# Normalised FFN and attention/Fourier mixer layers with split-precision Strassen matmuls

A Trainium2 kernel in Tile, and a series of changes to it. Each change is traced through the code, then its result is given.

The kernel alternates feed-forward and mixer stages over a 512 by 1024 activation `x` held in SBUF, and forms most products by Strassen combinations of high and low fp32r parts. `Stream` fetches weight granules up to `depth` items ahead, `Item.prep` splits each into `whi` and `wlo` on ScalarE and VectorE, and TensorE accumulates into banks of tag `ps` (eight buffers). Intermediate tiles share 23 slots of tag `k`; in the mixer the raw weight granules take these slots too, through `mix_raw`. Semaphores and slot waits are generated from tile accesses, and `tc.manual_schedule` blocks hold the named engines, mostly VectorE and ScalarE, to the order of the code.

## The inputs

The reference program's inputs, by name, type and shape:

~~~text
x: float32 [1, 512, 1024]
ffn1_norm: float32 [2, 1024]
ffn1_w_in: float32 [2, 1024, 5632]
ffn1_w_out: float32 [2, 2816, 1024]
mix_norm: float32 [2, 1024]
mix_w_in: float32 [2, 1024, 4096]
mix_gate_bias: float32 [2, 2, 1024]
na_rpb: float32 [2, 8, 15, 31]
na_w_out: float32 [2, 512, 1024]
f_w_out: float32 [2, 512, 1024]
mix_w_o: float32 [2, 1024, 1024]
ffn2_norm: float32 [2, 1024]
ffn2_w_in: float32 [2, 1024, 5632]
ffn2_w_out: float32 [2, 2816, 1024]
final_norm: float32 [1024]
~~~

## The kernel

This version passes the check below. Parts that the changes do not touch are left out, as marked.

~~~python
from contextlib import ExitStack, nullcontext
import numpy as np
import concourse.bass as bass
import concourse.tile as tile
from concourse import mybir
from concourse._compat import with_exitstack
F32 = mybir.dt.float32
F32R = mybir.dt.float32r
BF16 = mybir.dt.bfloat16
I32 = mybir.dt.int32
AF = mybir.ActivationFunctionType
ALU = mybir.AluOpType
AX = mybir.AxisListType
P = 128
D = 1024
T = 512
L = 2
DT = D // P
TB = T // P
FF = 2816
FT = FF // P
ROWS, GW, CB = 8, 64, 8
NH, DH = 8, 64
EPS = 1e-6
NEG = -1.0e30
WARM = 9
AHEAD = 2
ORDER = (1, 5, 2, 6, 7, 3, 4)
FETCH = 8
BAND = (0, 1, 3, 4)
NB = 5
CHUNK = (((0, 1, 10), (2, 3, 4, 5), (6, 7, 8, 9)), ((11, 12, 13), (14, 15, 16, 17), (18, 19, 20, 21)))
PLACE = {f: (h, c, i) for h in range(2) for c in range(3) for i, f in enumerate(CHUNK[h][c])}
def _granules():
    names, at = [], {}
    def put(*key):
        at[key] = len(names)
        names.append(key)
# ... lines 39 to 73 left out
GRAN, GRAN_AT = _granules()
# ... lines 75 to 77 left out
):
    nc = tc.nc
    V, S, G, PE = nc.vector, nc.scalar, nc.gpsimd, nc.tensor
    cp = ctx.enter_context(tc.tile_pool(name="cp", bufs=1))
    sp = ctx.enter_context(tc.tile_pool(name="sp", bufs=1))
    np_ = ctx.enter_context(tc.tile_pool(name="np", bufs=1))
    wp = ctx.enter_context(tc.tile_pool(name="wp", bufs=1))
    kp = ctx.enter_context(tc.tile_pool(name="kp", bufs=1))
    pp = ctx.enter_context(tc.tile_pool(name="pp", bufs=8, space=bass.MemoryType.PSUM))
    dp = ctx.enter_context(tc.tile_pool(name="dp", bufs=2, space=bass.MemoryType.DRAM))
    uid = [0]
    def nm(s):
        uid[0] += 1
        return f"{s}_{uid[0]}"
    def slot(dt=F32, s="k", shape=(4, 256)):
        return kp.tile([P, *shape], dt, tag="k", name=nm(s), bufs=23)
    def hilo(s):
        t = slot(F32R, s, (2, T))
        return t[:, 0, :], t[:, 1, :]
    def bank(s="ps"):
        return pp.tile([P, T], F32, tag="ps", name=nm(s))
    def pair(s="ps"):
        return [bank(s), bank(s)]
    x = cp.tile([P, TB, D], F32, tag="x", name="x")
    gn = cp.tile([P, 6 * DT], F32, tag="gn", name="gn")
    idents = cp.tile([P, 2, P], F32, tag="ident", name="ident")
    ident, mirror = idents[:, 0, :], idents[:, 1, :]
    ones = cp.tile([P, 1], F32, tag="ones", name="ones")
# ... lines 106 to 113 left out
        def __init__(self, key, n=1024, plus=None):
            self.key, self.n, self.plus, self.t = key, n, plus, None
# ... lines 116 to 123 left out
    class Item:
        def __init__(self, raw, add=None, neg=False, stage=0, parts=1, pieces=1, then=None):
            self.raw, self.add, self.neg, self.stage, self.parts = raw, add, neg, stage, parts
            self.pieces, self.then = pieces, then
# ... lines 128 to 135 left out
        def prep(self, nxt):
            n = self.raw.n
            hi = wp.tile([P, 1024], F32R, tag="whi", name=nm("whi"), bufs=3)[:, 0:n]
            lo = wp.tile([P, 1024], F32R, tag="wlo", name=nm("wlo"), bufs=3)[:, 0:n]
            t = self.raw.t
            self.summed()
            if self.neg:
                S.activation(hi, t, AF.Copy, scale=-1.0)
                self.last = V.scalar_tensor_tensor(lo, t, -1.0, hi.bitcast(F32), ALU.mult, ALU.subtract)
            else:
                for c in range(0, n, n // self.parts):
                    cs = slice(c, c + n // self.parts)
                    S.activation(hi[:, cs], t[:, cs], AF.Copy)
                    if nxt:
                        nxt.summed()
                    self.last = V.tensor_tensor(lo[:, cs], t[:, cs], hi[:, cs].bitcast(F32), ALU.subtract)
            if self.then:
                G.dma_start(out=t, in_=wst[GRAN_AT[self.then]][:, 0:n], accum_op=ALU.add)
            self.out = (hi, lo)
    def stage_items():
        items, st = [], 0
        def add(*a, **k):
            items.append(Item(*a, stage=st, **k))
        def strassen(s, name, idx, sizes, order, dma=False, behind=None):
            def key(q, g):
                return (s, name(q), idx, g) if g < 2 else (s, "h" + q, idx, 0)
# ... lines 162 to 184 left out
        def out_sizes(c):
            return (1024, 512) if c == 0 else (1024, 1024)
# ... lines 187 to 216 left out
    class Stream:
# ... lines 218 to 227 left out
        def prep(self, to):
            n = len(self.items)
            while self.prepped < min(to, n) and self.items[self.prepped].stage <= self.stage:
                self.fetch(self.prepped + self.depth)
                ahead = self.items[self.prepped + 1 : min(self.prepped + 2, self.loaded)]
                self.items[self.prepped].prep(ahead[0] if ahead else None)
                self.prepped += 1
        def enter(self, stage):
            self.stage = stage
            self.fetch(self.prepped + self.depth)
        def finish_stage(self):
            self.prep(len(self.items))
        def next(self, ahead=AHEAD):
            self.prep(self.pos + 1 + ahead)
            it = self.items[self.pos]
            self.pos += 1
            return it.out
# ... lines 245 to 257 left out
    def small(s, n=8):
        return sp.tile([P, 8], F32, tag=s, name=nm(s), bufs=2)[:, 0:n]
# ... lines 260 to 268 left out
    class Norm:
# ... lines 270 to 278 left out
        def squares(self, i, j, bs=(0, 1)):
            for tb in [2 * j + b for b in bs]:
                junk = sp.tile([P, T], BF16, tag="junk", name=nm("junk"), bufs=2)
                k = 4 * i + tb
                S.activation(junk, x[:, tb, i * T : (i + 1) * T], AF.Square, accum_out=self.ssq[:, k : k + 1])
        def tiles(self, i):
            if self.h[i] is None:
                self.h[i] = np_.tile([P, 4, T], F32R, tag="xh", name=nm("xh"), bufs=2)
                self.l[i] = np_.tile([P, 4, T], F32R, tag="xl", name=nm("xl"), bufs=2)
# ... lines 288 to 295 left out
        def later(self, *quads):
            self.due += quads
        def settle(self):
            while self.due:
                self.quad(*self.due.pop(0))
        def quad(self, i, j):
            self.quad_high(i, j)()
        def quad_high(self, i, j):
            self.tiles(i)
            js = slice(j * 256, (j + 1) * 256)
            hq, lq = self.h[i][:, :, js], self.l[i][:, :, js]
            raw = self.raw[i, j] = slot(F32, "xr")
            for k2 in range(2):
                tr = bank("tr").rearrange("p (a b) -> p a b", a=2)
                for k in range(2):
                    d = (4 * i + 2 * k2 + k) * P
                    for b in range(2):
                        PE.transpose(tr[:, k, b * P : (b + 1) * P], x[:, 2 * j + b, d : d + P], ident)
                for k in range(2):
                    kt = 2 * k2 + k
                    S.activation(raw[:, kt, :], tr[:, k, :], AF.Copy, scale=self.gain(4 * i + kt))
            S.activation(hq, raw, AF.Copy)
            return lambda: V.tensor_tensor(lq, raw, hq.bitcast(F32), ALU.subtract)
        def gain(self, kt):
            c = self.idx * DT + kt
            return gn[:, c : c + 1]
# ... lines 322 to 338 left out
        def inverses(self, a):
# ... lines 340 to 342 left out
            V.tensor_tensor(ms, self.ssq[:, a : a + 2], self.ssq[:, 4 + a : 6 + a], ALU.add)
            yield
            V.tensor_scalar(ms, ms, 1.0 / D, EPS, ALU.mult, ALU.add)
            S.activation(q, ms, AF.Sqrt)
            yield
            V.reciprocal(r, q)
            yield
            V.tensor_tensor(t, r, r, ALU.mult)
            yield
            V.scalar_tensor_tensor(t, t, -0.5, ms, ALU.mult, ALU.mult)
            yield
            V.scalar_tensor_tensor(r, t, 1.5, r, ALU.add, ALU.mult)
            yield
        def rstd(self):
            ms = small("ms", 4)
            with tc.high_priority():
                V.tensor_tensor(ms, self.ssq[:, 0:4], self.ssq[:, 4:8], ALU.add)
                V.tensor_scalar(ms, ms, 1.0 / D, EPS, ALU.mult, ALU.add)
                self.r = rsqrt(ms, 4)
            if self.mix:
                return
            self.rh, self.r2 = small("rh", 4), small("r2", 4)
            V.tensor_single_scalar(self.rh, self.r, 0.5, ALU.mult)
            V.tensor_tensor(self.r2, self.r, self.r, ALU.mult)
        def flip(self):
            pc = bank()
            PE.matmul(pc[:, 0:2], mirror, self.r[:, 3:1:-1], start=True, stop=True)
            self.rflip = small("rflip", 2)
            V.tensor_copy(self.rflip, pc[:, 0:2])
        def spread(self, R):
            row = dp.tile([T], F32, tag="row", name=nm("row"))
            dst = bass.AP(tensor=row.tensor, offset=row.offset, ap=[[1, P], [P, 4]])
            G.dma_start(out=dst, in_=self.r)
            src = bass.AP(tensor=row.tensor, offset=row.offset, ap=[[0, P], [1, T]])
            G.dma_start(out=R, in_=src)
    def late_low(parts, again=False):
# ... lines 379 to 381 left out
        for ps, lh, _, _, rl, _, stop in parts:
            PE.matmul(ps, lh, rl, start=False, stop=stop, skip_group_check=again)
    def product(ps, acts, kts, start, stop=True, again=False, hook=None, by_block=False, ahead=AHEAD):
        h, l, off = acts
        n = (len(kts) + 1) // 2
        def granule(i, w, b):
            res = []
            for k, kt in enumerate(kts[2 * i : 2 * i + 2]):
                c, z = slice(off + b * P, off + (b + 1) * P), slice(k * T, (k + 1) * T)
                res.append((
                    ps[b], h[:, kt, c], l[:, kt, c], w[0][:, z], w[1][:, z], start and i + k == 0,
                    stop and 2 * i + k == len(kts) - 1,
                ))
            return res
        if by_block:
            w = [ws.next() for _ in range(n)]
            for b in range(2):
                for i in range(n):
                    late_low(granule(i, w[i], b), again)
            return
        for i in range(n):
            w = ws.next(AHEAD if i < n - 1 else ahead)
            if i < n - 1:
                late_low(granule(i, w, 0) + granule(i, w, 1), again)
            else:
                late_low(granule(i, w, 0), again)
                late_low(granule(i, w, 1), again)
            if hook and i == 0:
                hook()
    def product_T(ps, acts, start):
        h, l, off = acts
        c = slice(off, off + 256)
        wh, wl = ws.next()
        for part in range(2):
            for m in range(2):
# ... lines 417 to 425 left out
    def combo(dst, in0, in1, op, s):
        V.tensor_tensor(dst, in0, in1, op)
        return parts(dst, s)
    def parts(src, s):
        h, l = slot(F32R, s + "h"), slot(F32R, s + "l")
        split(h, l, src)
        return h, l, 0
    K4 = list(range(4))
    def snap(ps):
        t = slot(F32, "sn", (2, T))
        for b in range(2):
            S.activation(t[:, b, :], ps[b], AF.Copy)
        return t
    def less(ps, t):
        for b in range(2):
            res = V.tensor_tensor(t[:, b, :], ps[b], t[:, b, :], ALU.subtract)
        return res
    def combos(norm, t4):
        norm.tiles(0)
        norm.tiles(1)
        raw, hx, lx = norm.raw, norm.h, norm.l
        acts = {1: (hx[0], lx[0], 0), 2: (hx[1], lx[1], 0), 3: (hx[1], lx[1], 256)}
        if t4:
            acts[4] = (*t4, 0)
        def combine(m):
            p, a, b, op = {
                5: ((0, 0), (0, 0), (0, 1), ALU.subtract),
                7: ((0, 1), (0, 1), (1, 1), ALU.subtract),
                6: ((0, 0), (1, 1), (0, 0), ALU.add),
                4: ((1, 0), (1, 0), (0, 0), ALU.subtract),
            }[m]
            V.tensor_tensor(raw[p], raw[a], raw[b], op)
            yield
            if m != 4 or not t4:
                acts[m] = (slot(F32R, f"t{m}h"), slot(F32R, f"t{m}l"), 0)
            h, l, _ = acts[m]
            S.activation(h, raw[p], AF.Copy)
            yield
            V.tensor_tensor(l, raw[p], h.bitcast(F32), ALU.subtract)
            yield
        return acts, combine
    def stage_ffn(norm, nxt, late):
        hx, lx = norm.h, norm.l
        at = {}
        def at_tile(h, j, c):
            if (h, j, c) not in at:
                at[h, j, c] = slot(F32, "at")
            return at[h, j, c]
        def to_at(a, j, f0, n):
            for q in range(0, n, 2):
                tr = bank("tr").rearrange("p (a b) -> p a b", a=2)
                for k in range(2):
                    for b in range(2):
                        PE.transpose(tr[:, k, b * P : (b + 1) * P], a[:, b, (q + k) * P : (q + k + 1) * P], ident)
                places = [PLACE[f0 + q + k] for k in range(2)]
                h, c, i = places[0]
                if places[1] == (h, c, i + 1):
                    S.activation(at_tile(h, j, c)[:, i : i + 2, :], tr, AF.Copy)
                else:
                    for k, (h, c, i) in enumerate(places):
                        S.activation(at_tile(h, j, c)[:, i, :], tr[:, k, :], AF.Copy)
        raw = norm.raw
        first = norm.idx == 0
        t4 = (hx[0][:, :, 256:512], lx[0][:, :, 256:512])
        pcl = [pair("cl"), pair("cl")] if first else None
        def plain(kt, w, kk, js):
            wh, wl = w
# ... lines 493 to 500 left out
        acts, steps_of = combos(norm, t4)
        def combine(m):
            for _ in steps_of(m):
                pass
        if first:
            for g in range(2):
                w = ws.next()
                for kk in range(2):
                    plain(2 * g + kk, w, kk, (0, 1))
            w2 = [ws.next(), ws.next()]
            for js in ((1,), (0,)):
                for g in range(2):
                    for kk in range(2):
                        plain(4 + 2 * g + kk, w2[g], kk, js)
            with tc.manual_schedule(engines={mybir.EngineType.DVE, mybir.EngineType.Activation}):
                b11, b12, b21, b22 = raw[0, 0], raw[0, 1], raw[1, 0], raw[1, 1]
                V.tensor_tensor(b11, b11, b12, ALU.subtract)
                V.tensor_tensor(b12, b12, b22, ALU.subtract)
                acts[5] = parts(b11, "t1")
                norm.squares(0, 0)
                norm.squares(1, 0)
# ... lines 522 to 524 left out
                acts[6] = parts(b22, "t2")
                ws.prep(ws.pos + 3)
                norm.squares(0, 1)
                norm.squares(1, 1)
# ... lines 529 to 542 left out
        def settle_at():
            while late_at:
                to_at(*late_at.pop(0))
# ... lines 546 to 556 left out
        def part(h, j, c):
            return at[h, j, c][:, 0 : len(CHUNK[0][c]), :]
# ... lines 559 to 563 left out
        def comb(dst, in0, in1, op):
            V.tensor_tensor(dst, in0, in1, op)
            return dst
        def update(ps, i, j, sign, bs=(0, 1)):
            for b in bs:
                v = x[:, 2 * j + b, i * T : (i + 1) * T]
                V.scalar_tensor_tensor(v, ps[b], 0.25 * sign, v, ALU.mult, ALU.add)
        steps = []
        for c in range(3):
            steps.append((1, c, lambda c=c: part(0, 0, c)))
# ... lines 574 to 583 left out
        def make(i):
            if i < len(steps) and i not in made:
                m, c, f = steps[i]
                made[i] = hl(f(), c, f"c{m}")
        def two(settle):
# ... lines 589 to 595 left out
            return pa, pb, s1, snap(pb)
        def second(s1):
            pc = pair("C")
            product(pc, acts[2], K4, True)
            less(pc, s1)
# ... lines 601 to 607 left out
        def half_times(g, r, u, to, j):
            V.tensor_tensor(to, u, r, ALU.mult)
            V.tensor_tensor(at_tile(0, j, 0)[:, 0:2, :], g, to, ALU.mult)
        def first_block():
# ... lines 612 to 616 left out
            def less_T(ps, t):
                V.tensor_tensor(t, ps.rearrange("p (m t) -> p m t", m=2), t, ALU.subtract)
            pa, ha = pair("A"), bank("hA")
            product(pa, acts[1], K4, True)
            combine(5)
            s1 = snap(pa)
            if len(norm.due) == 2:
                norm.quad(*norm.due.pop(0))
            product_T(ha, acts[1], True)
            h1 = snap_T(ha)
            pb, hb = pair("B"), bank("hB")
            product(pb, acts[5], K4, True)
            combine(6)
            sb = snap(pb)
            norm.settle()
            product_T(hb, acts[5], True)
# ... lines 633 to 636 left out
            s2 = snap(pa)
            combine(7)
            product_T(ha, acts[6], False)
            h2 = snap_T(ha)
# ... lines 641 to 645 left out
            less_T(hc, h1)
            combine(4)
            z1 = gate(s1, 0)
            r1 = half_gate(h1, 0)
# ... lines 650 to 652 left out
            less_T(ha, hsb)
            product(pb, acts[3], K4, False, again=True)
            less(pb, s2)
            z2 = gate(s2, 1)
            times(z2, [sb[:, 0, :], sb[:, 1, :]], 1)
# ... lines 658 to 666 left out
        if not first:
            R = slot(F32, "R", (2, T))[:, 0, :]
            first_block()
        for jb in range(0 if first else 1, NB):
            f0 = 2 + 4 * jb
            if first and jb == 0:
                with tc.manual_schedule(engines={mybir.EngineType.DVE, mybir.EngineType.Activation}):
                    pa = pair("A")
                    product(pa, acts[1], K4, True)
# ... lines 676 to 678 left out
                    s1 = snap(pa)
                    second(s1)
                    pb = pair("B")
                    product(pb, acts[5], K4, True)
                    sb = snap(pb)
                    norm.rstd()
            else:
                pa, pb, s1, sb = two(jb)
                settle_at()
            product(pa, acts[6], K4, False, again=True)
            s2 = snap(pa)
            settle_at()
            if jb or not first:
                second(s1)
            else:
                plain_out()
            z1 = gate(s1, 0)
            product(pa, acts[7], K4, False, again=True)
            less(pa, sb)
            product(pb, acts[3], K4, False, again=True)
            less(pb, s2)
            z2 = gate(s2, 1)
            times(z2, [sb[:, 0, :], sb[:, 1, :]], 1)
# ... lines 702 to 704 left out
            product(pa, acts[4], K4, False, again=True)
            times(z1, pa, 0)
            late_at += [(z2, 1, f0, 4), (z1, 0, f0, 4)]
        if late:
            tc.keep_in_program_order(S.activation(small("sq", 1), ones, AF.Sqrt))
        ps = {}
        for i, (m, c, _) in enumerate(steps):
            make(i)
            if i:
                make(i + 1)
            key = {6: 1, 4: 7}.get(m, m)
            if key not in ps:
                ps[key] = pair(f"o{key}")
            if m == 4 and c == 0 and nxt.mix:
                make(i + 2)
                ws.finish_stage()
                swap_pools(1)
            product(
                ps[key], made.pop(i), list(range(len(CHUNK[0][c]))), c == 0 and m in (1, 2, 3, 5, 7), c == 2,
                m in (4, 6), by_block=late and i == len(steps) - 1,
            )
            if i == 0:
                settle_at()
            if m == 4 and c == 0 and not late:
                with tc.manual_schedule(engines={mybir.EngineType.DVE, mybir.EngineType.Activation}):
                    make(i + 2)
                    nxt.quad(1, 1)
                    if nxt.mix:
                        nxt.low01 = nxt.quad_high(0, 1)
                    else:
                        nxt.quad(0, 1)
            make(i + 2)
            if i == 6 and not late:
                nxt.quad(0, 0)
            if m == 4 and c == 1:
                update(ps[1], 1, 0, 1)
            if m == 4 and c == 0 and late:
                gf[0] = slot(F32, "gf", (D,))
                nc.sync.dma_start(out=gf[0], in_=bass.AP(tensor=gfin.tensor, offset=gfin.offset, ap=[[0, P], [1, D]]))
            if c < 2:
                continue
            if m == 1:
                update(ps[1], 0, 0, -1)
            elif m == 2:
                update(ps[2], 0, 0, 1)
                nxt.squares(0, 0)
            elif m == 5:
                update(ps[5], 0, 1, 1)
                update(ps[5], 1, 1, -1)
            elif m == 6:
                update(ps[1], 1, 1, 1)
            elif m == 7:
                update(ps[7], 1, 1, 1)
                nxt.squares(1, 1)
                update(ps[1], 0, 1, -1)
            elif m == 3:
                update(ps[3], 0, 1, 1)
                nxt.squares(0, 1)
                if late:
                    make(i + 3)
            elif late:
                with (
                    tc.issue_after(ws.items[-1].last.ins),
                    tc.manual_schedule(engines={mybir.EngineType.DVE, mybir.EngineType.Activation}),
                ):
                    ready = nxt.inverses(2)
                    next(ready)
                    gained(2, 0)
                    next(ready)
                    gained(2, 1)
                    for _ in ready:
# ... lines 776 to 779 left out
                    root = [nxt.inverse(b, *nxt.terms(b)) for b in range(2)]
                    next(root[0])
                    gained(3, 0)
                    gained(3, 1)
                    scaled(nxt, 3)
                    update(ps[7], 1, 0, 1, (1,))
                    nxt.squares(1, 0, (1,))
                    next(root[1])
                    next(root[0])
                    gained(0, 0)
                    next(root[0])
                    gained(0, 1)
                    scaled(nxt, 0)
                    next(root[1])
                    next(root[1])
                    whole(nxt, 1, 0)
                    whole(nxt, 1, 1)
# ... lines 797 to 802 left out
    def half(tb, i=None):
        c = slice(0, D) if i is None else slice(i * T, (i + 1) * T)
        return ob[tb][:, c], x[:, tb, c], gf[0][:, c], out[:, tb, c]
    def gained(tb, i):
        if tb not in ob:
            ob[tb] = slot(F32, "o", (D,))
        o_, v, g, _ = half(tb, i)
# ... lines 810 to 814 left out
    def whole(norm, tb, i):
        if tb not in ob:
            ob[tb] = slot(F32, "o", (D,))
        o_, v, g, to = half(tb, i)
        V.scalar_tensor_tensor(o_, v, norm.inv[tb], g, ALU.mult, ALU.mult)
        nc.sync.dma_start(out=to, in_=o_)
    def stage_mixer(l, norm, nxt):
        mp = mix_pool[0]
        mir = mp.tile([P, P], F32R, tag="mir", name=nm("mir"), bufs=1)
        def tmp(dt=F32, s="x"):
            return mp.tile([P, T], dt, tag="tmp", name=nm(s), bufs=8)
        ch = mp.tile([P, 2, 2, P], F32R, tag="ch", name=nm("ch"), bufs=1)
        R = mp.tile([P, T], F32, tag="R", name=nm("R"), bufs=1)
# ... lines 828 to 831 left out
        def constants():
            for _ in range(2):
                dfs.append(hilo("dft"))
            rt = slot(F32, "rot", (2, T))
            for hl in range(2):
                for c in range(2):
                    tc.keep_in_program_order(G.dma_start(out=dfs[c][hl], in_=dft[hl, c]))
                src = bass.AP(tensor=rot.tensor, offset=rot.offset + hl * T, ap=[[0, P], [1, T]])
                rots.append(rt[:, hl, :])
                tc.keep_in_program_order(G.dma_start(out=rots[hl], in_=src))
        def proj_T(scale):
            ps = bank()
            wh, wl = ws.next()
            for kt in range(DT):
                c = slice(kt * P, (kt + 1) * P)
                mm3(ps, wh[:, c], wl[:, c], *xs[kt], kt == 0, kt == DT - 1)
            def out():
                t = tmp(s="q")
                V.tensor_tensor(t, ps, R, ALU.mult)
                hi, lo = hilo("q")
                if scale is None:
                    S.activation(hi, t, AF.Copy)
                else:
                    S.activation(hi, t, AF.Copy, scale=scale)
                def rest():
                    if scale is None:
                        V.tensor_tensor(lo, t, hi.bitcast(F32), ALU.subtract)
                    else:
                        V.scalar_tensor_tensor(lo, t, scale, hi.bitcast(F32), ALU.mult, ALU.subtract)
                    return hi, lo
                return rest
            return out
        def proj_UV():
            acts, combine = combos(norm, None)
            ws.depth = 8
            with tc.manual_schedule(engines={mybir.EngineType.DVE, mybir.EngineType.Activation}):
                steps = {m: combine(m) for m in (5, 6, 7, 4)}
                def step(m, n=1):
                    for _ in range(n):
                        next(steps[m])
                step(5)
                pa = pair("A")
                product(pa, acts[1], K4, True, hook=lambda: step(5, 2))
                norm.rstd()
                norm.spread(R)
                ws.prep(ws.pos + 3)
                low10 = norm.quad_high(*norm.due.pop(0))
                s1 = snap(pa)
                norm.low01()
                def second():
                    low10()
                    step(6, 2)
                pb = pair("B")
                product(pb, acts[5], K4, True, hook=second)
                sb = snap(pb)
                step(6)
                q0 = proj_T(DH**-0.5)
                step(7, 2)
                product(pa, acts[6], K4, False, again=True, hook=lambda: step(7))
                s2 = snap(pa)
                k0 = proj_T(None)
                step(4, 2)
                q0 = q0()
                step(4)
                pc = pair("C")
                product(pc, acts[2], K4, True)
                q[0] = q0()
                q1 = proj_T(DH**-0.5)
                k0 = k0()
                less(pc, s1)
                k[0] = k0()
                norm.flip()
                product(pa, acts[7], K4, False, again=True)
                q1 = q1()
                constants()
                less(pa, sb)
                q[1] = q1()
                product(pb, acts[3], K4, False, again=True)
            ws.depth = FETCH
            less(pb, s2)
            uh, ul = slot(F32R, "uh", (2, T)), slot(F32R, "ul", (2, T))
            split(uh, ul, s2)
            vt = [None] * 4
            def v_out(c, src):
                t = vt[c] = slot(F32R, "v", (2, T))
                split(t[:, 0, :], t[:, 1, :], src, norm.r[:, c : c + 1])
            for b in range(2):
                v_out(2 + b, sb[:, b, :])
            product(pa, acts[4], K4, False, again=True)
            us = []
            S.activation(mir, mirror, AF.Copy)
            for c in range(2):
                pm = bank()
                PE.matmul(pm, mir, uh[:, 1 - c, :], start=True, stop=False)
                PE.matmul(pm, mir, ul[:, 1 - c, :], start=False, stop=True)
                t = tmp(s="uf")
                S.activation(t, pm, AF.Copy, scale=norm.rflip[:, c : c + 1])
                both = []
                for op in (ALU.add, ALU.subtract):
# ... lines 931 to 940 left out
        def four_pos(g):
            ps = bank()
            gs = slice(g * P, (g + 1) * P)
            for par in range(2):
                cs = slice(par * 256, (par + 1) * 256)
                for c in range(2):
                    uh, ul = u[c][par]
                    dh, dl = dfs[c]
                    mm3(ps[:, cs], uh[:, gs], ul[:, gs], dh[:, cs], dl[:, cs], c == 0, c == 1)
            m1, m2, b_ = tmp(s="m1"), tmp(s="m2"), tmp(s="bt")
            V.tensor_tensor(m1, ps, rots[0], ALU.mult)
            V.tensor_tensor(m2, ps, rots[1], ALU.mult)
            V.tensor_tensor(b_[:, 0:256], m1[:, 0:256], m2[:, 256:512], ALU.add)
            V.tensor_tensor(b_[:, 256:512], m1[:, 256:512], m2[:, 0:256], ALU.subtract)
            hi, lo = hilo("b")
            split(hi, lo, b_)
            bt.append((hi, lo))
        def four_ch(g):
            bh, bl = bt[g]
            p1, p2 = bank(), bank()
            mm3(p1[:, 0:258], ch[:, 0, 0, :], ch[:, 0, 1, :], bh[:, 0:258], bl[:, 0:258], True, True)
            mm3(p2[:, 0:256], ch[:, 1, 0, :], ch[:, 1, 1, :], bh[:, 256:512], bl[:, 256:512], True, True)
            qs = tmp(s="fq")
            V.memset(qs[:, 0:1], 0.0)
            S.activation(qs[:, 1:256], p2[:, 1:256], AF.Copy)
            y = tmp(s="fy")
            V.tensor_tensor(y[:, 0:256], p1[:, 0:256], qs[:, 0:256], ALU.subtract)
            V.tensor_copy(y[:, 256:257], p1[:, 256:257])
            V.tensor_tensor(y[:, 511:256:-1], p1[:, 1:256], qs[:, 1:256], ALU.add)
            hi, lo = hilo("y")
            yv = y.rearrange("p (r b c) -> p b r c", r=8, b=8)
            hv = hi.rearrange("p (b r c) -> p b r c", b=8, r=8)
            S.activation(hv, yv, AF.Copy)
            V.tensor_tensor(lo.rearrange("p (b r c) -> p b r c", b=8, r=8), yv, hv.bitcast(F32), ALU.subtract)
            yf.append((hi, lo))
        o, q, k, bms = [], {}, {}, {}
        def proj_q(hp):
            q[hp] = proj_T(DH**-0.5)()()
        def proj_k(hp):
            k[hp] = proj_T(None)()()
        def bias_for(hp):
            bms[hp] = []
            for e in range(2):
                res = mp.tile([P, 3, 256], F32, tag="bm", name=nm("bm"), bufs=4)
                nc.sync.dma_start(out=res, in_=bias_in[(l * NH + 2 * hp + e)])
                bms[hp].append(res)
# ... lines 987 to 1001 left out
        def att_probs(i, ps):
            hp, pr = divmod(i, 2)
            s_ = [tmp(s="s"), tmp(s="s")]
            nmx = sp.tile([P, 4], F32, tag="nmx", name=nm("nmx"), bufs=4)
            sm = sp.tile([P, 4], F32, tag="sm", name=nm("sm"), bufs=4)
            rs = sp.tile([P, 4], F32, tag="rs", name=nm("rs"), bufs=4)
# ... lines 1008 to 1056 left out
        def att_outs(hp):
            o.append(hilo("o"))
            for i in (2 * hp, 2 * hp + 1):
                att_out(i, pt_.pop(i))
        def att_next(hp):
            if hp:
                for i in (2 * hp - 2, 2 * hp - 1):
                    pt_[i] = att_trans(sc.pop(i))
            if hp < 4:
                ps = [att_scores(i) for i in (2 * hp, 2 * hp + 1)]
                for i, p in zip((2 * hp, 2 * hp + 1), ps):
                    sc[i] = att_probs(i, p)
# ... lines 1069 to 1077 left out
        def fill(src, to, i, w=None):
            w = w or [ws.next(), ws.next()]
            for tb in range(TB):
                if tb % 2 == 0:
                    to[i, tb // 2] = slot(F32, "fs", (2, T))
                ps = rows_of(src, tb, w)
                S.activation(to[i, tb // 2][:, tb % 2, :], ps, AF.Copy)
                yield
        def gate_block(i, bias, acts, after):
            r = norm.r
            def arg(src, which, j):
                t = src if src is not None else slot(F32, "ga", (2, T))
                for b in range(2):
                    c = 2 * j + b
# ... lines 1092 to 1097 left out
            def gated(t, y):
                V.scalar_tensor_tensor(y, t, 1.0, y, ALU.add, ALU.mult)
# ... lines 1100 to 1104 left out
            def with_f(t, j):
                gated(t, fs[i, j])
                both(j)
# ... lines 1108 to 1114 left out
            for m in ORDER:
# ... lines 1116 to 1119 left out
                elif m == 5:
                    pb = pair("B")
                    product(pb, acts[5], K4, True)
                    sb = snap(pb)
                elif m == 6:
                    product(pa, acts[6], K4, False, again=True)
                    with tc.manual_schedule(engines={mybir.EngineType.Activation}):
                        s2 = snap(pa)
                        with_n(arg(s1, 0, 0), 0)
# ... lines 1129 to 1136 left out
                elif m == 3:
                    product(pb, acts[3], K4, False, again=True)
                    less(pb, s2)
                    with_n(arg(s2, 0, 1), 1)
                else:
                    product(pa, acts[4], K4, False, again=True)
                    with_f(arg(None, 1, 0), 0)
                if m in after:
                    after[m]()
            return ga if (i, 0) not in ns else [fs[i, 0], fs[i, 1]]
        def merge(i, ga, w, j):
            for b in range(2):
# ... lines 1149 to 1152 left out
        mq = {}
        def to_channels(i, ga, j):
            mq[i, j] = slot(F32, "mq")
            for q in range(2):
                tr = bank("tr").rearrange("p (a b) -> p a b", a=2)
                for k in range(2):
                    for b in range(2):
                        d = (2 * q + k) * P
                        PE.transpose(tr[:, k, b * P : (b + 1) * P], ga[j][:, b, d : d + P], ident)
                S.activation(mq[i, j][:, 2 * q : 2 * q + 2, :], tr, AF.Copy)
        u, vt = proj_UV()
        bias_for(0)
        vs = []
        for s in range(3):
            t = slot(F32R, "vs", (2, T))
            nc.sync.dma_start(out=t[0:64].bitcast(F32), in_=vt[s][64:128].bitcast(F32))
            nc.sync.dma_start(out=t[64:128].bitcast(F32), in_=vt[s + 1][0:64].bitcast(F32))
            vs.append(t)
        vch = {i: (t[:, 0, :], t[:, 1, :]) for i, t in ((0, vt[0]), (1, vs[0]), (2, vt[1]), (3, vs[1]), (4, vt[2]), (5, vs[2]), (6, vt[3]))}
        def f_rows():
            for i in range(2):
                yield from fill(yf, fs, i)
        f_fill = f_rows()
        def f_some(n):
            for _ in range(n):
                next(f_fill)
        proj_k(1)
        proj_q(2)
        for g in range(4):
            four_pos(g)
        att_next(0)
        bias_for(1)
        proj_k(2)
        for g in range(4):
            four_ch(g)
        proj_q(3)
        att_next(1)
        bias_for(2)
        att_outs(0)
        proj_k(3)
        f_some(1)
        att_next(2)
        bias_for(3)
        f_some(2)
        att_outs(1)
        f_some(1)
        B = {(i, j): [z[i].bitcast(F32)[:, :, j * 256 : (j + 1) * 256] for z in (hx, lx)] for i in range(2) for j in range(2)}
        def minus(p, q, s):
            t = [slot(F32, s), slot(F32, s)]
            for z in range(2):
                V.tensor_tensor(t[z], p[z], q[z], ALU.subtract)
                yield t
            V.tensor_tensor(t[0], t[0], t[1], ALU.add)
            yield t
        att_next(3)
        f_some(2)
        att_outs(2)
        f_some(1)
        first = minus(B[0, 0], B[0, 1], "t1")
        next(first)
        att_next(4)
        swap_pools(0)
        f_some(1)
        next(first)
        att_outs(3)
        t12, _ = next(first)
        ws.prep(ws.pos + 2)
        bias = []
        for which in range(2):
            b_ = slot(F32, "gb", (D,))
            src = bass.AP(tensor=gbias.tensor, offset=gbias.offset + (2 * l + which) * D, ap=[[0, P], [1, D]])
            nc.sync.dma_start(out=b_, in_=src)
            bias.append(b_)
        acts = {1: (hx[0], lx[0], 0), 2: (hx[1], lx[1], 0), 3: (hx[1], lx[1], 256), 4: (hx[0], lx[0], 256)}
        def high(src, s):
            h = slot(F32R, s + "h")
            S.activation(h, src, AF.Copy)
            return h
        def low(h, src, s):
            l_ = slot(F32R, s + "l")
            V.tensor_tensor(l_, src, h.bitcast(F32), ALU.subtract)
            return h, l_, 0
        with tc.manual_schedule(engines={mybir.EngineType.DVE, mybir.EngineType.Activation}):
            h1 = high(t12, "t1")
            ws.prep(ws.pos + 3)
            third = minus(B[0, 1], B[1, 1], "t3")
            next(third)
            acts[5] = low(h1, t12, "t1")
            for z in B[1, 1]:
                V.tensor_tensor(t12, t12, z, ALU.add)
            h2 = high(t12, "t2")
            next(third)
            acts[6] = low(h2, t12, "t2")
            w = [ws.next(), ws.next()]
        for _ in fill(o, ns, 0, w):
            pass
        def behind_weights():
            return tc.issue_after(ws.items[ws.prepped - 1].last.ins)
        def third_parts():
            with behind_weights():
                t3, _ = next(third)
                h3 = high(t3, "t3")
                acts[7] = low(h3, t3, "t3")
        def fourth():
            with behind_weights():
                V.tensor_tensor(t12, B[1, 0][0], t12, ALU.subtract)
                V.tensor_tensor(t12, t12, B[1, 0][1], ALU.add)
                split(hx[0][:, :, 256:512], lx[0][:, :, 256:512], t12)
        ga0 = gate_block(0, bias, acts, {1: third_parts, 6: fourth})
        ga1 = gate_block(1, bias, acts, {5: lambda: to_channels(0, ga0, 1), 2: lambda: to_channels(0, ga0, 0)})
        m00, m01 = mq[0, 0], mq[0, 1]
        a1 = parts(m00, "m1")
        a5 = combo(m00, m00, m01, ALU.subtract, "m5")
        w = [ws.next(), ws.next()]
        merge(1, ga1, w, 1)
        merge(1, ga1, w, 0)
        pa = pair("wA")
        product(pa, a1, K4, True, hook=lambda: to_channels(1, ga1, 1))
        put(pa, 0, 0, -1)
        m11 = mq[1, 1]
# ... lines 1273 to 1275 left out
        a2 = parts(m10, "m2")
        pb = pair("wB")
        product(pb, a5, K4, True)
        put(pb, 1, 1, -1)
        V.tensor_tensor(m01, m01, m11, ALU.subtract)
        a7 = parts(m01, "m7")
        a3 = parts(m11, "m3")
        pc = pair("wC")
        product(pc, a2, K4, True)
        with tc.manual_schedule(engines={mybir.EngineType.PE}):
            with tc.manual_schedule(engines={mybir.EngineType.DVE}):
                put(pc, 0, 0, 1, (0,))
                product(pa, a6, K4, False, again=True, ahead=1)
# ... lines 1289 to 1294 left out
            nxt.squares(1, 1)
            nxt.quad(0, 0)
            product(pb, a3, K4, False, again=True)
        put(pb, 0, 1, 1)
        nxt.squares(0, 1)
        product(pa, a4, K4, False, again=True, hook=lambda: nxt.quad(0, 1))
        put(pa, 1, 0, 1)
        nxt.squares(1, 0)
# ... lines 1303 to 1309 left out
    def ffn_raw(n):
        return scope_pool[0].tile([P, 1024], F32, tag="raw", name=nm("raw"), bufs=9)[:, 0:n]
    def mix_raw(n):
        return slot(F32, "raw", (1024,))
    scope_pool = [None]
    def swap_pools(kind, fetch=True):
        if scope[0]:
            scope[0].close()
        scope[0] = ExitStack()
        name = nm("stage")
        scope_pool[0] = scope[0].enter_context(tc.tile_pool(name=name, bufs=1, reuse_waits="tile"))
        if kind:
            mix_pool[0] = scope_pool[0]
            raw_pool[0] = mix_raw
        else:
            raw_pool[0] = ffn_raw
        if fetch:
            ws.enter(ws.stage + 1)
    S.dma_start(out=gn, in_=gains)
    swap_pools(0, False)
# ... lines 1330 to 1351 left out
def _units(w):
    k, m = w.shape
    return w.reshape(k // P, P, m // P, P).transpose(2, 0, 1, 3)
def _qk_granules(w_in):
    a = _units(w_in[:, 0:1024]).reshape(2, 4, DT, P, P).transpose(1, 0, 2, 3, 4).reshape(8, DT, P, P)
    return a.transpose(0, 2, 1, 3).reshape(8, P, DT * P)
def _wide(w, kts, c0):
    return np.concatenate([w[k * P : (k + 1) * P, c0 : c0 + T] for k in kts], axis=1)
# ... lines 1360 to 1405 left out
def _round12(a):
    b = np.ascontiguousarray(a, np.float32).view(np.uint32).astype(np.uint64)
    b = (b + 0x7FF + ((b >> 12) & 1)) & ~np.uint64(0xFFF)
    return b.astype(np.uint32).view(np.float32)
# ... lines 1410 to 1422 left out
def _constants():
# ... lines 1424 to 1431 left out
    rot = np.stack([np.tile(np.cos(phi), 2), np.tile(np.sin(phi), 2)]).astype(np.float32)
# ... lines 1433 to 1440 left out
def kernel(**inputs):
# ... lines 1442 to 1460 left out
    args = [nc.dram_tensor(k, v.shape, F32, kind="ExternalInput").ap() for k, v in arrays.items()]
    o = nc.dram_tensor("out_0_dram", (P, TB, D), F32, kind="ExternalOutput").ap()
# ... lines 1463 to 1469 left out
~~~

## The check

Each version is built for the chip and then run in the instruction-level simulator with its race detector on. The run must end, and the outputs must be finite and agree with the reference within bounds. A version can fail by a data race (a PSUM bank conflict among them), a semaphore race, a deadlock, NaN or inf, wrong values, a read of memory that it has not written, or a refusal by the build. The simulator fills memory that was never written with NaN and refuses most reads of bytes that still belong to an earlier tile. Tile gives a tile its slot at its first write; tiles of one tag take their slots in the order in which the code first writes them, while other ready work may be reordered; a deadlock over slots is found when the kernel is built.

## Change 1, to the kernel above

~~~diff
--- before.py
+++ after.py
@@ -455,7 +455,6 @@
                 4: ((1, 0), (1, 0), (0, 0), ALU.subtract),
             }[m]
             V.tensor_tensor(raw[p], raw[a], raw[b], op)
-            yield
             if m != 4 or not t4:
                 acts[m] = (slot(F32R, f"t{m}h"), slot(F32R, f"t{m}l"), 0)
             h, l, _ = acts[m]
@@ -729,10 +728,7 @@
                 with tc.manual_schedule(engines={mybir.EngineType.DVE, mybir.EngineType.Activation}):
                     make(i + 2)
                     nxt.quad(1, 1)
-                    if nxt.mix:
-                        nxt.low01 = nxt.quad_high(0, 1)
-                    else:
-                        nxt.quad(0, 1)
+                    nxt.quad(0, 1)
             make(i + 2)
             if i == 6 and not late:
                 nxt.quad(0, 0)
@@ -865,42 +861,43 @@
             acts, combine = combos(norm, None)
             ws.depth = 8
             with tc.manual_schedule(engines={mybir.EngineType.DVE, mybir.EngineType.Activation}):
-                steps = {m: combine(m) for m in (5, 6, 7, 4)}
-                def step(m, n=1):
-                    for _ in range(n):
-                        next(steps[m])
-                step(5)
+                t = {5: combine(5)}
+                def step(m):
+                    if m not in t:
+                        t[m] = combine(m)
+                    next(t[m])
+                def t1():
+                    step(5)
+                    step(5)
                 pa = pair("A")
-                product(pa, acts[1], K4, True, hook=lambda: step(5, 2))
+                product(pa, acts[1], K4, True, hook=t1)
                 norm.rstd()
                 norm.spread(R)
                 ws.prep(ws.pos + 3)
                 low10 = norm.quad_high(*norm.due.pop(0))
                 s1 = snap(pa)
-                norm.low01()
-                def second():
-                    low10()
-                    step(6, 2)
+                step(6)
                 pb = pair("B")
-                product(pb, acts[5], K4, True, hook=second)
+                product(pb, acts[5], K4, True, hook=low10)
                 sb = snap(pb)
                 step(6)
                 q0 = proj_T(DH**-0.5)
-                step(7, 2)
-                product(pa, acts[6], K4, False, again=True, hook=lambda: step(7))
+                step(7)
+                step(7)
+                product(pa, acts[6], K4, False, again=True)
                 s2 = snap(pa)
                 k0 = proj_T(None)
-                step(4, 2)
+                step(4)
                 q0 = q0()
                 step(4)
                 pc = pair("C")
                 product(pc, acts[2], K4, True)
                 q[0] = q0()
                 q1 = proj_T(DH**-0.5)
+                norm.flip()
                 k0 = k0()
                 less(pc, s1)
                 k[0] = k0()
-                norm.flip()
                 product(pa, acts[7], K4, False, again=True)
                 q1 = q1()
                 constants()
@@ -1177,14 +1174,14 @@
             for _ in range(n):
                 next(f_fill)
         proj_k(1)
-        proj_q(2)
         for g in range(4):
             four_pos(g)
+        proj_q(2)
         att_next(0)
         bias_for(1)
-        proj_k(2)
         for g in range(4):
             four_ch(g)
+        proj_k(2)
         proj_q(3)
         att_next(1)
         bias_for(2)
~~~

It drops the first `yield` of `combine`, completes `quad(0, 1)` in the FFN stage, moves `norm.flip()` ahead of `k0 = k0()`, and moves `proj_q(2)` and `proj_k(2)` after the `four_pos` and `four_ch` loops. Two things are to be checked: whether each `step(m)` sequence finishes `acts[m]` before its product, and whether `flip`'s `ps` bank is freed by work not queued behind `flip`'s own copy.

Without its first `yield`, `combine` has two: one after `S.activation(h, raw[p], AF.Copy)` and one after the subtraction into `l`. `t1` steps 5 twice inside the first product. 6 is stepped before and after `product(pb, acts[5], K4, True, hook=low10)`, 7 twice ahead of `product(pa, acts[6], K4, False, again=True)`, and 4 before and after `q0 = q0()`. Each `acts[m]` is complete before its product.

`flip` opens with `pc = bank()`, tag `ps`, eight buffers. `pa` and `pb` hold two each and are accumulated into again later. `pc` of `proj_UV` holds two until `less(pc, s1)`. The banks of `k0` and `q1` are unread, while `q0 = q0()` has released its own. That makes eight, so `flip`'s matmul needs a ninth.

The first release is `V.tensor_tensor(t, ps, R, ALU.mult)` inside `k0 = k0()`; the reads that free `pc`, `q1`, `pa` and `pb` come later still. The block fixes VectorE's order, and `V.tensor_copy(self.rflip, pc[:, 0:2])` stands ahead of them all. That copy waits for the matmul, the matmul for a bank, the bank for a read behind the copy.

Verdict: it deadlocks.

Result: the version deadlocked.

~~~text
DeadlockException: Deadlock detected!
Tile bm_760_3891 (needed by I-3892, InstDMACopy from kernel.py::982) is waiting for a slot of tag 'bm' of pool 'stage_526' (bufs=4); all of that tag's slots are held by bm_657_3410, bm_658_3412, bm_706_3649, bm_707_3651.
Tile ps_612_3225 (needed by I-3226, InstMatmult from kernel.py::369) is waiting for a slot of tag 'ps' of pool 'pp' (bufs=8); all of that tag's slots are held by A_552_2910, A_553_2911, B_575_3003, B_576_3004, C_600_3155, C_601_3156, ps_592_3115, ps_608_3194.
If the tiles on a line above must be live at the same time, raise bufs= for their tag or give some of them another tag.
  line 1460, in kernel: with tile.TileContext(nc) as tc:
~~~

## Change 2, to the kernel above

~~~diff
--- before.py
+++ after.py
@@ -455,7 +455,6 @@
                 4: ((1, 0), (1, 0), (0, 0), ALU.subtract),
             }[m]
             V.tensor_tensor(raw[p], raw[a], raw[b], op)
-            yield
             if m != 4 or not t4:
                 acts[m] = (slot(F32R, f"t{m}h"), slot(F32R, f"t{m}l"), 0)
             h, l, _ = acts[m]
@@ -729,10 +728,7 @@
                 with tc.manual_schedule(engines={mybir.EngineType.DVE, mybir.EngineType.Activation}):
                     make(i + 2)
                     nxt.quad(1, 1)
-                    if nxt.mix:
-                        nxt.low01 = nxt.quad_high(0, 1)
-                    else:
-                        nxt.quad(0, 1)
+                    nxt.quad(0, 1)
             make(i + 2)
             if i == 6 and not late:
                 nxt.quad(0, 0)
@@ -865,32 +861,33 @@
             acts, combine = combos(norm, None)
             ws.depth = 8
             with tc.manual_schedule(engines={mybir.EngineType.DVE, mybir.EngineType.Activation}):
-                steps = {m: combine(m) for m in (5, 6, 7, 4)}
-                def step(m, n=1):
-                    for _ in range(n):
-                        next(steps[m])
-                step(5)
+                t = {5: combine(5)}
+                def step(m):
+                    if m not in t:
+                        t[m] = combine(m)
+                    next(t[m])
+                def t1():
+                    step(5)
+                    step(5)
                 pa = pair("A")
-                product(pa, acts[1], K4, True, hook=lambda: step(5, 2))
+                product(pa, acts[1], K4, True, hook=t1)
                 norm.rstd()
                 norm.spread(R)
                 ws.prep(ws.pos + 3)
                 low10 = norm.quad_high(*norm.due.pop(0))
                 s1 = snap(pa)
-                norm.low01()
-                def second():
-                    low10()
-                    step(6, 2)
+                step(6)
                 pb = pair("B")
-                product(pb, acts[5], K4, True, hook=second)
+                product(pb, acts[5], K4, True, hook=low10)
                 sb = snap(pb)
                 step(6)
                 q0 = proj_T(DH**-0.5)
-                step(7, 2)
-                product(pa, acts[6], K4, False, again=True, hook=lambda: step(7))
+                step(7)
+                step(7)
+                product(pa, acts[6], K4, False, again=True)
                 s2 = snap(pa)
                 k0 = proj_T(None)
-                step(4, 2)
+                step(4)
                 q0 = q0()
                 step(4)
                 pc = pair("C")
@@ -1177,14 +1174,14 @@
             for _ in range(n):
                 next(f_fill)
         proj_k(1)
-        proj_q(2)
         for g in range(4):
             four_pos(g)
+        proj_q(2)
         att_next(0)
         bias_for(1)
-        proj_k(2)
         for g in range(4):
             four_ch(g)
+        proj_k(2)
         proj_q(3)
         att_next(1)
         bias_for(2)
~~~

It drops the first `yield` of `combine`, creates the generators on demand, completes `quad(0, 1)` in the FFN stage, and moves `proj_q(2)` and `proj_k(2)` after the `four_pos` and `four_ch` loops. Two things are to be checked: whether the remaining `step(m)` calls match the remaining yields and write `acts[m]` before its product, and whether the 23 `k` slots serve the new first-write order without a cycle.

`combine` now yields after `S.activation(h, raw[p], AF.Copy)` and after the subtraction into `l`. 5, 6, 7 and 4 get two `step` calls each. Those of 5 run in the first product's hook, those of 6 end after `sb = snap(pb)`, those of 7 stand ahead of the `acts[6]` product, and those of 4 end after `q0 = q0()`. Every `acts[m]` precedes its product.

In `proj_UV` only the first writes of `t6h` and `t7l` move, each ahead of one `ws.next`. At `t7l` the slots outside the granules hold three `xr`, `s1`, `sb`, two `t6` and two `t7`: nine of 23, which leaves fourteen for the eight items asked for.

`four_pos` and `four_ch` never call `ws.next`, so granule order stays. The four `b` tiles are written with `q[2]` absent, and no more slots are held than in the kernel. When `q[2]` comes, `four_pos` has finished with the two `dft` tiles and `rot`, so the held tiles are a subset of those at the kernel's last `b` write. Each `four_ch(g)` reads `bt[g]` before writing its `y`, one slot back for one taken, and `k[2]` completes the same set. The `tmp` and `ps` tiles of `four_pos`, `four_ch` and the two moved projections are last read within the same call. No cycle arises.

Verdict: it passes the check.

Result: the version passed the check.

## Change 3, on top of change 2

~~~diff
--- before.py
+++ after.py
@@ -859,7 +859,7 @@
             return out
         def proj_UV():
             acts, combine = combos(norm, None)
-            ws.depth = 8
+            ws.depth = 7
             with tc.manual_schedule(engines={mybir.EngineType.DVE, mybir.EngineType.Activation}):
                 t = {5: combine(5)}
                 def step(m):
@@ -894,10 +894,10 @@
                 product(pc, acts[2], K4, True)
                 q[0] = q0()
                 q1 = proj_T(DH**-0.5)
+                norm.flip()
                 k0 = k0()
                 less(pc, s1)
                 k[0] = k0()
-                norm.flip()
                 product(pa, acts[7], K4, False, again=True)
                 q1 = q1()
                 constants()
~~~

It lowers `ws.depth` in `proj_UV` from 8 to 7 and moves `norm.flip()` from after `k[0] = k0()` to before `k0 = k0()`. Two things are to be checked: whether every granule is still fetched before `Item.prep` reads its `raw.t`, and whether `flip`'s bank can be had while `pa`, `pb`, `pc`, `k0` and `q1` hold theirs, given the fixed DVE order.

`Stream.prep` runs `self.fetch(self.prepped + self.depth)` ahead of `self.items[self.prepped].prep(...)`. With 7 the request still covers the item about to be split and six after it, and `ahead` is cut at `self.loaded`. Every `raw.t` has its load before `Item.prep` reads it.

Tag `ps` has eight buffers. At the new place of `norm.flip()`, `pa` and `pb` hold two each, since `product(pa, acts[7], K4, False, again=True)` and `product(pb, acts[3], K4, False, again=True)` are still to come. `pc` holds two for `less(pc, s1)`. `proj_T` has given one bank to `k0` and one to `q1`, both unread. All eight are taken, and `PE.matmul(pc[:, 0:2], mirror, ...)` in `flip` asks for a ninth.

VectorE follows the code here. Its next instruction is `V.tensor_copy(self.rflip, pc[:, 0:2])`, which needs that matmul. Behind it stand the multiply by `R` in `k0 = k0()`, `less(pc, s1)` and `q1 = q1()`, the only reads that could free the `k0`, `pc` and `q1` banks; `pa` and `pb` end later still. The matmul waits for a bank, the bank for VectorE, VectorE for the matmul, and nothing in that circle can move.

Verdict: it deadlocks.

Result: the version deadlocked.

~~~text
DeadlockException: Deadlock detected!
Tile bm_760_3891 (needed by I-3892, InstDMACopy from kernel.py::982) is waiting for a slot of tag 'bm' of pool 'stage_526' (bufs=4); all of that tag's slots are held by bm_657_3410, bm_658_3412, bm_706_3649, bm_707_3651.
Tile ps_611_3223 (needed by I-3224, InstMatmult from kernel.py::369) is waiting for a slot of tag 'ps' of pool 'pp' (bufs=8); all of that tag's slots are held by A_552_2910, A_553_2911, B_574_3000, B_575_3001, C_599_3153, C_600_3154, ps_591_3113, ps_607_3192.
If the tiles on a line above must be live at the same time, raise bufs= for their tag or give some of them another tag.
  line 1460, in kernel: with tile.TileContext(nc) as tc:
~~~

## Change 4, on top of change 2

~~~diff
--- before.py
+++ after.py
@@ -859,7 +859,7 @@
             return out
         def proj_UV():
             acts, combine = combos(norm, None)
-            ws.depth = 8
+            ws.depth = 6
             with tc.manual_schedule(engines={mybir.EngineType.DVE, mybir.EngineType.Activation}):
                 t = {5: combine(5)}
                 def step(m):
~~~

It lowers `ws.depth` in `proj_UV` from 8 to 6, so fewer weight granules are fetched ahead there until `ws.depth = FETCH`. Two things are to be checked: whether `Stream.prep` still has each item's `raw.t` loaded before `Item.prep` and `summed` read it, and whether the `k` slots taken by `mix_raw`, interleaved differently with the other `slot` tiles, are released without a cycle.

`Stream.prep` calls `self.fetch(self.prepped + self.depth)` and only then `self.items[self.prepped].prep(...)`. With 6 the request reaches from the item about to be split to the fifth after it. `nxt.summed()` is called only for an item inside `min(self.prepped + 2, self.loaded)`. So both reads of `raw.t` follow that granule's load.

In `proj_UV` a granule is now first written up to two items later, while the other `k` tiles keep their mutual order. At each of their first writes the granules already placed are a subset of those placed under 8, so no tile finds fewer free slots.

After `ws.depth = FETCH` the next fetch lies in `product(pa, acts[4], K4, False, again=True)` and asks for eight items, so two loads catch up. Held then are `s1`, `t4h`, `t4l`, `q[0]`, `k[0]`, `q[1]`, two `dft`, `rot`, `uh`, `ul` and two `v`: 13, and with one slot for each of eight items 21 of 23. The reads that freed `s2` and `sb` stand earlier and use neither late granule. From that call the fetch index equals that of depth 8, and so does the order of first writes.

Verdict: it passes the check.

Result: the version passed the check.

## Change 5, on top of change 2

~~~diff
--- before.py
+++ after.py
@@ -859,7 +859,7 @@
             return out
         def proj_UV():
             acts, combine = combos(norm, None)
-            ws.depth = 8
+            ws.depth = 5
             with tc.manual_schedule(engines={mybir.EngineType.DVE, mybir.EngineType.Activation}):
                 t = {5: combine(5)}
                 def step(m):
@@ -894,10 +894,10 @@
                 product(pc, acts[2], K4, True)
                 q[0] = q0()
                 q1 = proj_T(DH**-0.5)
+                norm.flip()
                 k0 = k0()
                 less(pc, s1)
                 k[0] = k0()
-                norm.flip()
                 product(pa, acts[7], K4, False, again=True)
                 q1 = q1()
                 constants()
~~~

It lowers `ws.depth` in `proj_UV` from 8 to 5 and moves `norm.flip()` from after `k[0] = k0()` to before `k0 = k0()`. Two things are to be checked: whether the bank for `flip`'s matmul is released by reads that the DVE order places ahead of the `rflip` copy, and whether the shallower fetch loads each granule before `Item.prep` needs it and orders the `k` slots without a cycle.

`flip` draws its bank from tag `ps`, which has eight buffers. At its new place, ahead of `k0 = k0()`, two belong to `pa` and two to `pb`, which later products with `again=True` still accumulate into. Two belong to `pc`, which `less(pc, s1)` has yet to read. One each belongs to `proj_T`'s results for `k0` and `q1`; the one for `q0` went back when `q0 = q0()` multiplied it by `R`. Eight of eight are held.

The block keeps VectorE in code order. `V.tensor_copy(self.rflip, pc[:, 0:2])` comes first, then `k0`'s multiply by `R`, then `less(pc, s1)`, then `q1`'s multiply. So every read that could release a bank is queued behind the copy. The copy needs `flip`'s matmul, the matmul needs a ninth bank, and the bank needs one of those reads: the circle is closed.

`self.fetch(self.prepped + self.depth)` with 5 still covers the item that `Item.prep` splits next. No more granules than before then occupy the `k` slots at each first write in `proj_UV`. A fetch takes no `ps` buffer, so the depth cannot open the circle, and the build stops on it.

Verdict: it deadlocks.

Result: the version deadlocked.

~~~text
DeadlockException: Deadlock detected!
Tile bm_760_3891 (needed by I-3892, InstDMACopy from kernel.py::982) is waiting for a slot of tag 'bm' of pool 'stage_526' (bufs=4); all of that tag's slots are held by bm_657_3410, bm_658_3412, bm_706_3649, bm_707_3651.
Tile ps_609_3219 (needed by I-3220, InstMatmult from kernel.py::369) is waiting for a slot of tag 'ps' of pool 'pp' (bufs=8); all of that tag's slots are held by A_552_2910, A_553_2911, B_572_2996, B_573_2997, C_598_3151, C_599_3152, ps_591_3113, ps_605_3188.
If the tiles on a line above must be live at the same time, raise bufs= for their tag or give some of them another tag.
  line 1460, in kernel: with tile.TileContext(nc) as tc:
~~~
